# A change to a kernel

A Trainium2 kernel in raw Bass. Each change is traced through the code before it is run; then its result is given, and at the end why.

## The inputs

From the reference program:

~~~python
D_MODEL = 1024
BATCH = 1
SEQ = 512
DEPTH = 2
DEC_BATCH = 8
DEC_SEQ = 1
PAST_LEN = 2048
PAGE_SIZE = 128
PLE_DIM = 256
N_MIXERS = 2
N_A = (DEPTH + 1) // 2
N_B = DEPTH // 2
EPS = 1e-6
ML_HEADS = 4
ML_DV = D_MODEL // ML_HEADS
ML_DK = ML_DV // 2
ML_CHUNK = 64
ML_HK = ML_HEADS * ML_DK
ML_IN = 2 * ML_HK + 2 * D_MODEL + 2 * ML_HEADS
FORGET_BIAS = 3.0
SW_HEADS = 16
SW_KV_HEADS = 4
SW_HD = D_MODEL // SW_HEADS
SW_GROUP = SW_HEADS // SW_KV_HEADS
WINDOW = 128
SW_BLOCK = WINDOW
SW_IN = (SW_HEADS + 2 * SW_KV_HEADS) * SW_HD
ROPE_THETA = 10000.0
D_FF = 2816
CONV_W = 3
kernel_name = "hybrid_mlstm_swa_convffn_decode_step"
_drawn_inputs = setup_inputs
def setup_inputs(seed: int = 0) -> dict:
    key = jax.random.key(seed)
    ks = iter(jax.random.split(key, 32))
    def nrm(shape, scale=1.0):
        return jax.random.normal(next(ks), shape, jnp.float32) * scale
    nbuf = min(WINDOW, PAST_LEN)
    D = D_MODEL
    return {
        "x_prompt": nrm((BATCH, SEQ, D)),
        "x_sample": nrm((DEC_BATCH, DEC_SEQ, D)),
        "p_prompt": nrm((DEPTH, BATCH, SEQ, PLE_DIM)),
        "p_sample": nrm((DEPTH, DEC_BATCH, DEC_SEQ, PLE_DIM)),
        "state_mlstm_C": nrm((N_A, DEC_BATCH, ML_HEADS, ML_DK, ML_DV)),
        "state_mlstm_n": nrm((N_A, DEC_BATCH, ML_HEADS, ML_DK)),
        "state_mlstm_m": nrm((N_A, DEC_BATCH, ML_HEADS)),
        "cache_swa_k": nrm((N_B, DEC_BATCH, nbuf, SW_KV_HEADS, SW_HD)),
        "cache_swa_v": nrm((N_B, DEC_BATCH, nbuf, SW_KV_HEADS, SW_HD)),
        "state_conv": nrm((DEPTH, DEC_BATCH, CONV_W - 1, 2 * D_FF)),
        "g_pre_mix": 1.0 + nrm((DEPTH, D), 0.02),
        "g_post_mix": 1.0 + nrm((DEPTH, D), 0.02),
        "g_pre_ffn": 1.0 + nrm((DEPTH, D), 0.02),
        "g_post_ffn": 1.0 + nrm((DEPTH, D), 0.02),
        "g_ple": 1.0 + nrm((DEPTH, D), 0.02),
        "ml_w_in": nrm((N_A, D, ML_IN), D ** -0.5),
        "ml_b_gate": nrm((N_A, 2 * ML_HEADS), 0.1) + jnp.repeat(jnp.array([0.0, FORGET_BIAS], jnp.float32), ML_HEADS),
        "ml_w_out": nrm((N_A, D, D), D ** -0.5),
        "sw_w_in": nrm((N_B, D, SW_IN), D ** -0.5),
        "sw_sinks": nrm((N_B, SW_HEADS), 0.5),
        "sw_w_out": nrm((N_B, SW_HEADS * SW_HD, D), (SW_HEADS * SW_HD) ** -0.5),
        "ffn_w_up": nrm((DEPTH, D, 2 * D_FF), D ** -0.5),
        "ffn_conv_w": nrm((DEPTH, CONV_W, 2 * D_FF), CONV_W ** -0.5),
        "ffn_conv_b": nrm((DEPTH, 2 * D_FF), 0.02),
        "ffn_w_down": nrm((DEPTH, D_FF, D), D_FF ** -0.5),
        "ple_w_proj": nrm((DEPTH, PLE_DIM, D), PLE_DIM ** -0.5),
        "ple_w_gate": nrm((DEPTH, D, D), D ** -0.5),
    }
def setup_inputs(seed=0):
    import zlib
    import numpy as np
    out = dict(_drawn_inputs(seed))
    spreads = {}
    factors = {'g_post_ffn': 3.377, 'g_ple': 200.0, 'sw_sinks': 8.0}
    for name, (base, spread) in spreads.items():
        noise = np.random.default_rng([zlib.crc32(name.encode()), seed]).standard_normal(out[name].shape)
        drawn = base * np.exp(spread * noise) if base else spread * noise
        out[name] = __import__('jax').numpy.asarray(drawn.astype(out[name].dtype))
    for name, factor in factors.items():
        out[name] = (out[name] * factor).astype(out[name].dtype)
    return out
~~~

## The kernel

This version passes the check below. Parts that the changes do not touch are left out, as marked.

~~~python
from contextlib import ExitStack
import concourse.bass as bass
from concourse import mybir
F32 = mybir.dt.float32
F32R = mybir.dt.float32r
BF16 = mybir.dt.bfloat16
ALU = mybir.AluOpType
ACT = mybir.ActivationFunctionType
AXX = mybir.AxisListType.X
P = 128
D = 1024
KT = D // P
SEQ, DEC = 512, 8
T = SEQ + DEC
HT = T // 2
NL = 2
# ... lines 17 to 25 left out
FT = 22
UP = 2 * FT
DKH = FT // 2
EKT = 2
KMAX = DKH
# ... lines 31 to 45 left out
NRING, NEXTRA = 3, 5
# ... lines 47 to 71 left out
        _last[_slot] = _c
        _c += 1
READ0, YREAD0, ACC0, SUM, MA0 = {}, {}, {}, {}, {}
_r = _y = _a = _n = _m = 0
# ... lines 76 to 84 stand in the diff
        _m += SPLIT
    if _s == "qkv":
        _a += 1 + KT
    for _h in (0, 1) if _s in ("mout", "sout", "down0", "down1") else (0,) if _s == "qkv" else ():
        _n += 1
        SUM[_s, _h] = _n
XSET = {"kv": 0, "mout": KT, "up0": 2 * KT, "ple0": 4 * KT, "qkv": 6 * KT, "sout": 7 * KT, "up1": 7 * KT + 4 * NB + 1,
        "ple1": 9 * KT + 4 * NB + 1}
SQ0 = {"kv": 0, "up0": KT, "ple0": 3 * KT, "up1": 5 * KT, "ple1": 7 * KT}
ADD0 = {"mout": 0, "down0": 2 * KT, "sout": 4 * KT, "down1": 6 * KT}
# ... lines 95 to 101 stand in the diff
C_SEL = 5 * P
C_THREE = C_SEL + NH * P
C_EYE = C_THREE + DEC
C_ALL = C_EYE + DEC * DEC
SSTEP = 40
STOK = 32 * (NH - 1) + DEC
class Chain:
    def __init__(self, eng, sem):
        self.eng, self.sem, self.n = eng, sem, 0
    def did(self, ins):
        ins.then_inc(self.sem, 1)
        self.n += 1
    def link(self, ins):
        self.did(ins)
        self.eng.wait_ge(self.sem, self.n)
def build(nc, g):
    with ExitStack() as ctx:
        def at(name, shape, offset, dt=F32):
            return nc.alloc_sbuf_tensor_at(name, shape, dt, offset=offset)
        def size(shape, width=4):
            n = width
            for s in shape[1:]:
                n *= s
            return (n + 31) // 32 * 32
        class Region:
            def __init__(self, start):
                self.top = start
            def __call__(self, name, shape, dt=F32):
                t = at(name, shape, self.top, dt)
                self.top += size(shape, 2 if dt == BF16 else 4)
# ... lines 132 to 135 left out
        def psum(name, shape):
            return ctx.enter_context(nc.psum_tensor(name, shape, F32))
# ... lines 138 to 143 left out
        blocks = [KMAX] * NRING + [KT] * NEXTRA
# ... lines 145 to 153 left out
        cg = sb("cg", [P, T])
        cv = sb("cv", [P, T])
        rotated = at("rotated", [P, 2, T], sb.top)
        sq = sb("sq", [P, 2, T])
        acc = sb("acc", [P, T])
        rstd = sb("rstd", [P, T])
# ... lines 160 to 171 left out
        ones = const[:, C_ONES:C_ONES + P]
# ... lines 173 to 285 left out
        sums = psum("sums", [P, 2, 512])
# ... lines 287 to 297 left out
        s_fold = sem("pre_squares_added")
        s_raw0 = [sem(f"first_weights_in{c}") for c in range(2)]
        s_high0, s_low0 = sem("first_weights_high"), sem("first_weights_low")
        s_mm, s_read = sem("chunk_done"), sem("tile_read")
        s_eps, s_h = sem("eps_set"), sem("embedding_added")
        s_xh, s_xr, s_sq, s_squ = sem("x_high"), sem("x_ready"), sem("squared"), sem("squares_summed")
        s_acc, s_ss, s_root, s_rootp = sem("acc_done"), sem("sum_ready"), sem("root_ready"), sem("pre_root_ready")
        s_yr, s_dve, s_act = sem("y_read"), sem("dve_step"), sem("act_step")
# ... lines 306 to 349 left out
        def tokens(q):
            return slice(q * HT, (q + 1) * HT)
# ... lines 352 to 405 left out
        def turned(gi):
# ... lines 407 to 413 left out
        def _(sp):
# ... lines 415 to 418 left out
            for c in range(2):
                sp.dma_start(raw[c][:, HALF:2 * HALF], g.weights["kv"][c, :, HALF:2 * HALF]).then_inc(s_raw[c], 16)
# ... lines 421 to 461 left out
        def band_and_sinks(pool):
# ... lines 463 to 482 left out
            for dst, src in ((kc[:, :, :, 0:WINDOW], g.kc_in), (vc[:], g.vc_in)):
                pool.dma_start(dst, src).then_inc(s_cache, 16)
# ... lines 485 to 516 left out
        def _(pool):
# ... lines 518 to 539 left out
            for n in range(NH):
                pool.dma_start(mspread[n], g.m_rows[n:n + 1, :].to_broadcast([P, SEQ])).then_inc(s_mspread, 16)
# ... lines 542 to 594 left out
            for layer in range(NL):
                up, down, ple = f"up{layer}", f"down{layer}", f"ple{layer}"
# ... lines 597 to 614 left out
                if layer == 0:
                    pool.wait_ge(s_mm, CHUNK0["ple0"] + 1 + NEXTRA)
                    nc.gpsimd.memset(qpad[:], 0.0).then_inc(s_qz, 1)
                    for dst, src in ((sinks[:], g.sinks), (cos_t[:], g.cos_t), (sin_t[:], g.sin_t)):
                        pool.dma_start(dst, src).then_inc(s_swc, 16)
# ... lines 620 to 627 left out
                    pool.wait_ge(s_ss, SUM["qkv", 0])
                    nc.gpsimd.memset(acc[:], 0.0).then_inc(s_acc, 1)
# ... lines 630 to 635 left out
        def _(act):
# ... lines 637 to 645 left out
            def root(stage, q, dst):
                act.wait_ge(s_ss, SUM[stage, q])
                nc.scalar.activation(dst[:, tokens(q)], sums[:, q, 0:HT], ACT.Sqrt, bias=eps[:, 0:1],
                                     scale=1.0 / D).then_inc(s_root, 1)
            def pre_root(stage, q):
                act.wait_ge(s_squ, KT + PREROOT[stage, q])
                nc.scalar.activation(rstd[:, tokens(q)], sums[:, q, 0:HT], ACT.Sqrt, bias=eps[:, 0:1],
                                     scale=1.0 / (32 * D if (stage, q) in GROUPED else D)).then_inc(s_rootp, 1)
            def group_sums(stage, q):
                act.wait_ge(s_psum, GROUPED[stage, q])
                nc.scalar.activation(square(stage, q, 0), sums[:, q, 0:HT], ACT.Copy).then_inc(s_psumr, 1)
            def inputs(stage, k, q, layer, norm):
# ... lines 658 to 660 left out
                nc.scalar.activation(square(stage, q, k), h[:, k, tokens(q)], ACT.Square).then_inc(s_sq, 1)
            def y_unit(stage, y, c, q, layer, norm):
# ... lines 663 to 675 left out
                if k >= 2:
                    act.wait_ge(s_acc, acc0 + k - 1)
                nc.scalar.activation(sq[:, k % 2, tokens(q)], src, ACT.Square).then_inc(s_yr, 1)
# ... lines 679 to 706 left out
            nc.scalar.activation(gpart[:], sums[:, 0, 0:HT], ACT.Copy).then_inc(s_gpart, 1)
# ... lines 708 to 779 left out
            def feed_forward(layer, mixer, y, beside):
                up, down, pw, ple = f"up{layer}", f"down{layer}", f"pw{layer}", f"ple{layer}"
                if layer:
                    act.wait_ge(s_out, 16 * STORED_L0)
                for c in range(KT):
                    if c + NRING < KT:
                        high(mixer, c + NRING)
                    if c == KT - 2:
                        load_sqrt()
                    y_unit(mixer, y, c, 0, layer, G_POST_MIX)
                    beside(c)
                root(mixer, 0, cg)
                y_unit(mixer, y, 0, 1, layer, G_POST_MIX)
                y_unit(mixer, y, 1, 1, layer, G_POST_MIX)
                inputs(up, 0, 0, layer, G_PRE_FFN)
                inputs(up, 1, 0, layer, G_PRE_FFN)
                y_unit(mixer, y, 2, 1, layer, G_POST_MIX)
# ... lines 797 to 799 left out
                y_unit(mixer, y, 3, 1, layer, G_POST_MIX)
                high(up, 1)
                inputs(up, 4, 0, layer, G_PRE_FFN)
                y_unit(mixer, y, 4, 1, layer, G_POST_MIX)
# ... lines 804 to 806 left out
                y_unit(mixer, y, 5, 1, layer, G_POST_MIX)
                inputs(up, 7, 0, layer, G_PRE_FFN)
                y_unit(mixer, y, 6, 1, layer, G_POST_MIX)
                y_unit(mixer, y, 7, 1, layer, G_POST_MIX)
                root(mixer, 1, cg)
                pre_root(up, 0)
                for k in range(KT):
# ... lines 814 to 820 stand in the diff
                def hid_high(p):
                    act.wait_ge(s_gated, FT * layer + p + 1)
                    nc.scalar.activation(touch[:], eps[:], ACT.Copy)
                    nc.scalar.activation(hidH[:, p, :], cv[:], ACT.Copy).then_inc(s_hh, 1)
                for c in range(UP):
                    if c > SPLIT:
                        high(*ahead(up, c + 2))
                    r, dst = c % 2, (cg, cv)[c % 2]
                    if r:
                        act.wait_ge(s_cc, UP * layer + c)
                        nc.scalar.activation(cg[:], cg[:], ACT.Silu).then_inc(s_silu, 1)
# ... lines 832 to 836 left out
                    nc.scalar.activation(dst[:], u[:, r, 2:], ACT.Identity, bias=taps[:, r, 3:4],
                                         scale=taps[:, r, 2:3]).then_inc(s_ca, 1)
                hid_high(FT - 1)
                for c in range(COUNT[down] - 2):
                    high(down, c + 2)
# ... lines 842 to 844 left out
                    if c % 2:
                        k = c // 2
                        act.wait_ge(s_mm, CHUNK0[down] + c + 1)
                        src = bank(down, k)[:, :, 0:HT]
                        nc.scalar.activation(halves(y_down[:, k, :]), src, ACT.Copy,
                                             scale=gains[:, layer, G_POST_FFN, k:k + 1])
                        if k >= 2:
                            act.wait_ge(s_acc, ACC0[down] + k)
                        nc.scalar.activation(halves(sq[:, k % 2, :]), src, ACT.Square).then_inc(s_yr, 1)
                high(pw, 0)
                load_sqrt()
                def p_copy(j):
                    for q in range(2):
# ... lines 858 to 861 left out
                        nc.scalar.activation(pwo[:, j, tokens(q)], p_bank(j)[:, q, 0:HT], ACT.Copy).then_inc(s_pwr, 1)
                def ple_input(k, q):
                    inputs(ple, k, q, layer, G_PLE)
                y_unit(down, y_down, KT - 1, 0, layer, G_POST_FFN)
                root(down, 0, cg)
                for k in range(3):
                    ple_input(k, 0)
                high(pw, 1)
# ... lines 870 to 877 stand in the diff
                ple_input(6, 0)
                p_copy(3)
                ple_input(7, 0)
                high(ple, 0)
# ... lines 882 to 884 left out
                ple_input(0, 1)
                group_sums(ple, 0)
                p_copy(6)
                high(ple, 2)
                ple_input(1, 1)
                p_copy(7)
                ple_input(2, 1)
                pre_root(ple, 0)
                ple_input(3, 1)
                for k in range(4, KT):
                    ple_input(k, 1)
                high(ple, 3)
                group_sums(ple, 1)
# ... lines 898 to 904 left out
                def last_sigmoid():
                    for i, piece in enumerate(PIECES):
                        act.wait_ge(s_read, READ0[ple] + KT + i)
                        nc.scalar.activation(sg[3][:, piece], sg[3][:, piece], ACT.Sigmoid).then_inc(s_sig, 1)
                def next_high(c):
                    if layer + 1 < NL:
# ... lines 911 to 913 left out
                        if c >= 2:
                            act.wait_ge(s_acc, ACC0["qkv"] + c)
                        nc.scalar.activation(sq[:, c % 2, :], h[:, c, :], ACT.Square).then_inc(s_psq, 1)
# ... lines 917 to 980 left out
            for c in range(COUNT["qkv"]):
# ... lines 982 to 991 left out
                if c == 0:
                    act.wait_ge(s_ss, SUM["qkv", 0])
# ... lines 994 to 1009 left out
        def _(pe):
# ... lines 1011 to 1019 left out
            def half_product(c, w, x, k, q, out, first, last):
                wh, wl = (t[SLOT[c]][:, w * P:w * P + P] for t in (wH, wL))
                nc.tensor.matmul(out, wh, x[0][:, k, tokens(q)], start=first, stop=False)
                nc.tensor.matmul(out, wh, x[1][:, k, tokens(q)], start=False, stop=False)
                return nc.tensor.matmul(out, wl, x[0][:, k, tokens(q)], start=False, stop=last)
            def weights_ready(c):
                pe.wait_ge(s_low, c + 1)
            def chunk(stage, k0, x, fresh=False, between=lambda k: None):
# ... lines 1028 to 1030 left out
                for k in range(KT):
# ... lines 1032 to 1034 left out
                    if k < KT - 1:
                        between(k)
                mm.then_inc(s_mm, 1)
            def free_after(stage, k0):
                r = READ0[stage]
                if stage == "kv":
# ... lines 1041 to 1048 left out
            def square_group(stage, q, part):
                pe.wait_ge(s_sq, SQ0[stage] + KT * q + 4 * part + 4)
                if part == 0:
                    pe.wait_ge(s_root, ROOT[POST[stage], q])
                for j in range(4):
                    mm = nc.tensor.matmul(sums[32 * j:32 * j + 32, q, 0:HT], ones[:, 0:32], square(stage, q, 4 * part + j),
                                          start=(part == 0), stop=(part == 1), skip_group_check=True)
                if part:
                    mm.then_inc(s_psum, 1)
            def square_sum(stage, q):
                if (stage, q) in GROUPED:
# ... lines 1060 to 1082 stand in the diff
                    j = 2 * (k % 2) + q
                    mm = nc.tensor.matmul(sums[32 * j:32 * j + 32, 0, 0:HT], wg[:, k, :], h[:, k, tokens(q)],
                                          start=(k < 2), stop=(k >= KT - 2), skip_group_check=True)
                return mm
            def first_product(c, k, w, xpart, start=False):
                for q in range(2):
                    nc.tensor.matmul(bank("kv", c)[:, q, 0:HT], w[SLOT[c]][:, k * P:k * P + P], xpart[:, k, tokens(q)],
# ... lines 1090 to 1250 left out
            def mixer_units(stage, q, between):
                for k0 in range(KT):
# ... lines 1253 to 1259 left out
                    if n >= 4:
                        pe.wait_ge(s_yr, YREAD0[stage] + n - 3)
# ... lines 1262 to 1265 left out
                    for k in range(KT):
# ... lines 1267 to 1273 left out
                        if q == 1:
                            between(k0, k)
                    mm.then_inc(s_mm if q else s_ma, 1)
                    if q == 0:
                        between(k0)
            def first_half(stage, c, freed, between=lambda k: None):
                weights_ready(CHUNK0[stage] + c)
                pe.wait_ge(*freed)
                out = bank(stage, c)[:, 0, 0:HT]
                for k in range(KT):
                    if c == 0:
                        pe.wait_ge(s_xr, XSET[stage] + k + 1)
                    mm = half_product(CHUNK0[stage] + c, k, X, k, 0, out, k == 0, k == KT - 1)
                    between(k)
                mm.then_inc(s_ma, 1)
            def second_half(stage, c, k0, k1):
                out = bank(stage, c)[:, 1, 0:HT]
                for k in range(k0, k1):
                    if c == 0:
                        pe.wait_ge(s_xr, XSET[stage] + KT + k + 1)
                    mm = half_product(CHUNK0[stage] + c, k, X, k, 1, out, k == 0, k == KT - 1)
                if k1 == KT:
                    mm.then_inc(s_mm, 1)
# ... lines 1297 to 1303 left out
            def feed_forward(layer, mixer, beside):
                up, down, pw, ple = f"up{layer}", f"down{layer}", f"pw{layer}", f"ple{layer}"
                mixer_units(mixer, 0, beside)
                def between(c, k):
                    if (c, k) == (0, 4):
# ... lines 1309 to 1329 stand in the diff
                d0, hid = CHUNK0[down], (hidH, hidL)
                for k0 in range(KT - 1):
                    for part in range(2):
                        c = d0 + 2 * k0 + part
# ... lines 1334 to 1336 left out
                        if part == 0:
                            if k0 < 2:
                                pe.wait_ge(s_read, READ0[up] + UP - 1 + k0)
                            else:
                                pe.wait_ge(s_yr, YREAD0[down] + k0 - 1)
                        for k in range(DKH):
                            mm = product(c, k, hid, part * DKH + k, bank(down, k0), k == 0 and part == 0,
                                         k == DKH - 1 and part == 1)
                        mm.then_inc(s_mm, 1)
                pe.wait_ge(s_yr, YREAD0[down] + KT - 2)
                for q in range(2):
                    out = bank(down, KT - 1)[:, q, 0:HT]
                    for part in range(2):
# ... lines 1350 to 1352 left out
                        for k in range(DKH):
                            mm = half_product(c, k, hid, part * DKH + k, q, out, k == 0 and part == 0,
                                              k == DKH - 1 and part == 1)
                            if q == 1 and part == 0 and k == 4:
                                y_sum(down, 0)
# ... lines 1358 to 1360 left out
                        mm.then_inc(s_ma, 1)
                pe.wait_ge(s_pr, layer + 1)
                for j in range(KT):
                    c, jj = CHUNK0[pw] + j // 4, j % 4
                    if jj == 0:
                        weights_ready(c)
                    for q in range(2):
                        if j >= 2:
                            pe.wait_ge(s_pwr, 2 * KT * layer + 2 * (j - 2) + q + 1)
# ... lines 1370 to 1376 stand in the diff
                        square_group(ple, 0, 1)
                yd = YREAD0[down]
                square_sum(ple, 0)
                first_half(ple, 0, (s_yr, yd + KT - 1))
                first_half(ple, 1, (s_pwr, 2 * KT * (layer + 1)))
                first_half(ple, 2, (s_pwr, 2 * KT * (layer + 1)))
                for k in range(3):
                    for c in range(SPLIT):
                        second_half(ple, c, k, k + 1)
                square_group(ple, 1, 0)
                square_group(ple, 1, 1)
                for c in range(SPLIT):
                    second_half(ple, c, 3, 4)
                square_sum(ple, 1)
                for c in range(SPLIT):
                    second_half(ple, c, 4, KT)
# ... lines 1393 to 1399 left out
            def turn_values():
# ... lines 1401 to 1407 left out
                for i in range(2):
                    mm = nc.tensor.transpose(sums[0:DEC, 0, i * P:i * P + P], vs[:, i, SEQ:T], ident)
# ... lines 1410 to 1489 left out
            def sample_turn():
                pe.wait_ge(s_spn, 2)
                nc.tensor.transpose(side[:, 0, 0:P], sp[:, 0:P], ident)
                nc.tensor.matmul(side[:, 0, P:2 * P], ones, spd, start=True, stop=True).then_inc(s_spt, 1)
# ... lines 1494 to 1504 left out
            def first_chunks():
# ... lines 1506 to 1517 left out
                pe.wait_ge(s_acc, ACC0["qkv"] + KT + 1)
                pe.wait_ge(s_rootp, PREROOT["ple0", 1])
                for q in range(2):
                    mm = nc.tensor.matmul(sums[:, q, 0:HT], ones, acc[:, tokens(q)], start=True, stop=True)
                mm.then_inc(s_ss, 1)
# ... lines 1523 to 1525 left out
            for c in range(2, COUNT["qkv"]):
# ... lines 1527 to 1542 left out
                chunk("qkv", c, (pxH, pxL), between=attend)
# ... lines 1544 to 1572 left out
        def _(dve):
            chain = Chain(dve, s_dve)
            def low(stage, k):
                c = CHUNK0[stage] + k
                j, n = SLOT[c], depth(c) * P
# ... lines 1578 to 1594 stand in the diff
                nc.vector.scalar_tensor_tensor(out=xL[:, k, tokens(q)], in0=h[:, k, tokens(q)],
                                               scalar=gains[:, layer, norm, k:k + 1],
                                               in1=xH[:, k, tokens(q)].bitcast(F32), op0=ALU.mult, op1=ALU.subtract
                                               ).then_inc(s_xr, 1)
            def residual(post, pre, y, layer, g_pre):
                def step(k, q):
                    n = ADD0[post] + KT * q
                    if k < KT:
                        if n + k >= 2:
                            dve.wait_ge(s_added, n + k - 1)
                        nc.vector.tensor_tensor(update(k), y[:, k, tokens(q)], cg[:, tokens(q)], ALU.mult
                                                ).then_inc(s_update, 1)
                    if 1 <= k <= KT:
                        dve.wait_ge(s_update, n + k)
                        nc.vector.tensor_tensor(h[:, k - 1, tokens(q)], h[:, k - 1, tokens(q)], update(k - 1), ALU.add
# ... lines 1610 to 1613 left out
            def scaled_read(stage, c, dst, rows=P, scale=1.0):
                dve.wait_ge(s_mm, CHUNK0[stage] + c + 1)
                nc.vector.scalar_tensor_tensor(out=halves(dst), in0=bank(stage, c)[0:rows, :, 0:HT], scalar=scale,
                                               in1=halves(rstd[0:rows, :]), op0=ALU.mult, op1=ALU.mult
                                               ).then_inc(s_read, 1)
                dve.wait_ge(s_read, READ0[stage] + c + 1)
            def first_read(stage, c, dst):
                dve.wait_ge(s_ma, MA0[stage] + c + 1)
                nc.vector.tensor_tensor(dst[:, tokens(0)], bank(stage, c)[:, 0, 0:HT], rstd[:, tokens(0)], ALU.mult)
            def second_read(stage, c, dst):
                dve.wait_ge(s_mm, CHUNK0[stage] + c + 1)
                nc.vector.tensor_tensor(dst[:, tokens(1)], bank(stage, c)[:, 1, 0:HT], rstd[:, tokens(1)], ALU.mult
                                        ).then_inc(s_read, 1)
                dve.wait_ge(s_read, READ0[stage] + c + 1)
            def add_unit(stage, c, q):
                dve.wait_ge(s_yr, YREAD0[stage] + KT * q + c + 1)
                dve.wait_ge(s_acc, ACC0[stage] + 1 + KT * q + c)
                nc.vector.tensor_tensor(acc[:, tokens(q)], acc[:, tokens(q)], sq[:, c % 2, tokens(q)], ALU.add
                                        ).then_inc(s_acc, 1)
            def clear_acc():
                nc.vector.memset(acc[:], 0.0).then_inc(s_acc, 1)
# ... lines 1635 to 1641 left out
            nc.vector.tensor_tensor(wg[:, :, 0:2 * NH], gatein[:, 0:GIN].rearrange("p (k m) -> p k m", k=KT),
                                    gains[:, 0, G_PRE_MIX, :].unsqueeze(2).to_broadcast([P, KT, 2 * NH]), ALU.mult
# ... lines 1644 to 1656 left out
            dve.wait_ge(s_sq, KT)
            chain.did(nc.vector.tensor_tensor(squares[:, 0:4, :], squares[:, 0:4, :], squares[:, 4:8, :], ALU.add))
            low("kv", 2)
            dve.wait_ge(s_dve, chain.n)
# ... lines 1661 to 1667 stand in the diff
                    dve.wait_ge(s_gsum, 1)
                    nc.vector.scalar_tensor_tensor(out=halves(cg[0:GROWS, :]), in0=sums[0:GROWS, :, 0:HT], scalar=1.0,
                                                   in1=halves(rstd[0:GROWS, :]), op0=ALU.mult, op1=ALU.mult
                                                   ).then_inc(s_gread, 1)
                    dve.wait_ge(s_gread, 1)
                    dve.wait_ge(s_gb, 16)
                    chain.did(nc.vector.tensor_scalar(ig, cg[0:NH, :], gbias[0:NH, 0:1], None, ALU.add))
                    chain.link(nc.vector.tensor_scalar(fg, cg[GATE2:GATE2 + NH, :],
                                                       gbias[GATE2:GATE2 + NH, 0:1], None, ALU.add))
                    nc.vector.scalar_tensor_tensor(out=ea, in0=fg, scalar=-1.0, in1=fg, op0=ALU.mult, op1=ALU.min
                                                   ).then_inc(s_nabs, 1)
            def running_gates():
                dve.wait_ge(s_const, 16)
                dve.wait_ge(s_ln, 1)
                chain.link(nc.vector.scalar_tensor_tensor(out=fg, in0=fg, scalar=0.0, in1=ea, op0=ALU.min,
                                                          op1=ALU.subtract))
                chain.link(nc.vector.tensor_tensor_scan(out=brow[:], data0=ones[0:NH, 0:1].to_broadcast([NH, SEQ]),
                                                        data1=fg[:, 0:SEQ], initial=0.0, op0=ALU.mult, op1=ALU.add))
            def running_maxima():
                chain.link(nc.vector.tensor_tensor(ig[:, 0:SEQ], ig[:, 0:SEQ], brow[:], ALU.subtract))
                chain.link(nc.vector.tensor_tensor_scan(out=mrow[:], data0=ig[:, 0:SEQ], data1=ig[:, 0:SEQ],
                                                        initial=0.0, op0=ALU.max, op1=ALU.max))
            def shift_rows():
                chain.link(nc.vector.tensor_tensor(brow[:], brow[:], mrow[:], ALU.add))
                dve.wait_ge(s_st, 32)
                chain.link(nc.vector.tensor_tensor(srow[:, 0, :], fg[:, SEQ:T], minit[:], ALU.add))
                chain.did(nc.vector.tensor_copy(mout[:, 0:1], brow[:, SEQ - 1:SEQ]))
                chain.link(nc.vector.tensor_tensor(mout[:, 1:], srow[:, 0, :], ig[:, SEQ:T], ALU.max))
                chain.did(nc.vector.tensor_tensor(srow[:, 0, :], srow[:, 0, :], mout[:, 1:], ALU.subtract))
                chain.did(nc.vector.tensor_tensor(srow[:, 1, :], ig[:, SEQ:T], mout[:, 1:], ALU.subtract))
                nc.vector.tensor_scalar(srow[:, 2, :], mout[:, 1:], -1.0, None, ALU.mult).then_inc(s_rows, 1)
            def turn_blocks(group, n0, n1):
                for n in range(n0, n1):
                    a, b = divmod(n, 4)
                    rows, features = slice(32 * b, 32 * b + 32), slice(32 * a, 32 * a + 32)
                    if group == 0:
                        dst = ktok[rows, :, :, features].rearrange("p j n f -> p n j f")
                        src = kvq[features, 0:NH, 0:SEQ].rearrange("p n (j b t) -> p b n j t", b=4, t=32)[:, b]
                    else:
                        i, m = 4 * group, 2 * (group - 1)
                        dst = vtok[rows, :, m:m + 2, 0:2 * P].rearrange("p j n (h a f) -> p a n h j f", h=2, f=32)[:, a]
# ... lines 1709 to 1712 left out
            def rows_to_columns(out, rows):
                blocks = rows.rearrange("p (j b t) -> p j b t", b=4, t=32)
# ... lines 1715 to 1811 left out
            def denominators(n, pairs=(0, 1)):
                for i in pairs:
# ... lines 1814 to 1820 left out
                    nc.vector.reciprocal(r, r).then_inc(s_den, 1)
# ... lines 1822 to 1832 left out
            for c in range(COUNT["qo"]):
                if c == COUNT["qo"] - 1:
                    dve.wait_ge(s_snum, DEC)
                    nc.vector.tensor_copy(stok[:], sums[0:STOK, 1, 0:DV]).then_inc(s_stok, 1)
# ... lines 1837 to 1865 left out
            def sample_outputs():
# ... lines 1867 to 1872 left out
                dve.wait_ge(s_dve, chain.n)
# ... lines 1874 to 1896 left out
            def feed_forward(layer, mixer, y, beside):
                up, down, pw, ple = f"up{layer}", f"down{layer}", f"pw{layer}", f"ple{layer}"
                for c in range(KT):
                    beside(c)
                    if c + NRING < KT:
                        low(mixer, c + NRING)
                    if c < KT - 1:
                        add_unit(mixer, c, 0)
                dve.wait_ge(s_cw, 32 * (layer + 1))
                for j in range(CW - 1):
                    chain.did(nc.vector.tensor_tensor(prev[:, :, j, :], prev[:, :, j, :],
                                                      convw[:, :, j:j + 1].to_broadcast([P, UP, DEC]), ALU.mult))
                dve.wait_ge(s_dve, chain.n)
# ... lines 1910 to 1916 stand in the diff
                step(2, 0)
                add_unit(mixer, 1, 1)
                step(3, 0)
                step(4, 0)
                add_unit(mixer, 2, 1)
                low(up, 0)
                step(5, 0)
                add_unit(mixer, 3, 1)
                step(6, 0)
                low(up, 1)
                step(7, 0)
                add_unit(mixer, 4, 1)
                step(8, 0)
                step(9, 0)
# ... lines 1931 to 1941 stand in the diff
                low(up, 3)
                pre_one_over(up, 1)
                def read_up(c):
                    if c > 1:
# ... lines 1946 to 1948 left out
                def conv(c):
                    r, dst = c % 2, (cg, cv)[c % 2]
# ... lines 1951 to 1953 left out
                    nc.vector.tensor_tensor(dst[:, SEQ:], dst[:, SEQ:], prev[:, c, 0, :], ALU.add)
                    nc.vector.scalar_tensor_tensor(out=dst[:, 0:SEQ], in0=ur[:, 1:SEQ + 1], scalar=taps[:, r, 1:2],
                                                   in1=dst[:, 0:SEQ], op0=ALU.mult, op1=ALU.add).then_inc(s_c1, 1)
# ... lines 1957 to 1959 left out
                    nc.vector.scalar_tensor_tensor(out=dst[:, 0:SEQ], in0=ur[:, 0:SEQ], scalar=taps[:, r, 0:1],
                                                   in1=dst[:, 0:SEQ], op0=ALU.mult, op1=ALU.add).then_inc(s_cc, 1)
                    if r:
                        dve.wait_ge(s_silu, FT * layer + c // 2 + 1)
                        dve.wait_ge(s_cc, UP * layer + c + 1)
                        nc.vector.tensor_tensor(cv[:], cg[:], cv[:], ALU.mult).then_inc(s_gated, 1)
# ... lines 1966 to 1979 left out
                for c in range(COUNT[down] - 2):
                    low(down, c + 2)
# ... lines 1982 to 1984 left out
                    if c % 2:
                        k = c // 2
                        dve.wait_ge(s_yr, YREAD0[down] + k + 1)
                        dve.wait_ge(s_acc, ACC0[down] + k + 1)
                        nc.vector.tensor_tensor(acc[:], acc[:], sq[:, k % 2, :], ALU.add).then_inc(s_acc, 1)
                low(pw, 0)
                dve.wait_ge(s_yr, YREAD0[down] + KT)
                dve.wait_ge(s_acc, ACC0[down] + KT)
# ... lines 1993 to 2004 stand in the diff
                        low(ple, {1: 0, 3: 1, 4: 2}[k])
                def gate_read(c):
                    (scaled_read if c > 1 else second_read)(ple, c, sg[c % 4])
                pre_one_over(ple, 0)
# ... lines 2009 to 2020 left out
                def embed_square(c):
                    dve.wait_ge(s_psq, c + 1)
                    dve.wait_ge(s_acc, ACC0["qkv"] + c + 1)
                    nc.vector.tensor_tensor(acc[:], acc[:], sq[:, c % 2, :], ALU.add).then_inc(s_acc, 1)
                def gated_sum(c):
# ... lines 2026 to 2031 left out
                    nc.vector.tensor_tensor(h[:, c, :], h[:, c, :], cv[:], ALU.add).then_inc(s_h, 1)
# ... lines 2033 to 2040 left out
                def last_chunk():
# ... lines 2042 to 2055 left out
                    def add(i):
                        piece = PIECES[i]
                        dve.wait_ge(s_side, n + i)
                        nc.vector.tensor_tensor(h[:, c, piece], h[:, c, piece], cv[:, piece], ALU.add).then_inc(s_h, 1)
# ... lines 2060 to 2118 left out
            def turned_values():
# ... lines 2120 to 2124 left out
                nc.vector.tensor_copy(vnew[:], sums[0:DEC, 0, 0:2 * P]).then_inc(s_vtr, 1)
# ... lines 2126 to 2155 left out
            def sample_turn_read():
# ... lines 2157 to 2166 left out
                dve.wait_ge(s_dve, chain.n)
# ... lines 2168 to 2188 left out
            def normalise(gi):
# ... lines 2190 to 2192 left out
                chain.link(nc.vector.reciprocal(sm[:, k, 1, :], sm[:, k, 1, :]))
# ... lines 2194 to 2199 left out
            def turn_read(gi):
# ... lines 2201 to 2203 left out
                n = slice(turned(gi), 3 * P)
# ... lines 2205 to 2220 left out
                if c == 6:
                    dve.wait_ge(s_xh, XSET["sout"] + 4 * NB + 1)
                    nc.vector.tensor_tensor(xL[:, :, SEQ:T], att[:, :, SEQ:T], xH[:, :, SEQ:T].bitcast(F32), ALU.subtract
                                            ).then_inc(s_xr, 1)
# ... lines 2225 to 2231 stand in the diff
                if c == 2:
                    turned_values()
                g = c + 1 - FIRST
                if 1 < g < BESIDE:
# ... lines 2236 to 2302 left out
def kernel(**inputs):
# ... lines 2304 to 2310 left out
    both = lambda x, y: _features(np, np.concatenate([x, y], axis=0))
    hk = NH * P
    gates = 2 * hk + 2 * D + np.arange(2 * NH)
    kv = seq(hk, NH) + seq(2 * hk, KT)
# ... lines 2315 to 2317 left out
    qkv = seq((NQ + NKV) * HD, 2) + seq(NQ * HD, 2) + list(qcols.reshape(KT, P))
# ... lines 2319 to 2326 left out
    for layer in range(NL):
# ... lines 2328 to 2382 left out
    rows = o["newrows"].reshape(NL, P, FT, 2, 2 + DEC).transpose(0, 4, 3, 2, 1).reshape(NL, 2 + DEC, UP * P)
# ... lines 2384 to 2395 left out
~~~

## The check

Each version is built for the chip and then run in the instruction-level simulator with its race detector on. The run must end, and the outputs must be finite and agree with the reference within bounds. A version can fail by a data race, a semaphore race, a deadlock, NaN or inf, wrong values, a read of memory that it has not written, or a refusal by the build. The simulator fills memory that was never written with NaN and refuses most reads of bytes that still belong to an earlier tile. The race detector takes semaphore waits and drains, with what follows from them, as order. Queue order serves between TensorE's matmuls and transposes, except in the row-tile case below; on another engine it does not order a compute instruction's write after an earlier compute instruction's read, whatever the distance. It also counts as data races, when nothing orders them, two engines on one PSUM bank and 32-partition quadrant, reads included; two matmuls from different row tiles of one tiling mode into one bank and quadrant; and two Pool instructions in which different Q7 cores both read or both write the same 16 partitions, the cores being counted from each operand's start partition. A wait on an engine's compute instruction covers its earlier compute instructions. Most reads of SBUF or PSUM bytes last written under another tensor's name are refused, padding included.

## Change 1, to the kernel above

~~~diff
--- before.py
+++ after.py
@@ -76,9 +76,9 @@
 for _s in ORDER:
     READ0[_s], YREAD0[_s], ACC0[_s], MA0[_s] = _r, _y, _a, _m
     if _s in ("mout", "sout"):
-        _y, _a, _m = _y + 2 * KT, _a + 2 * KT, _m + KT
+        _y, _a, _m = _y + 2 * KT, _a + 2 * KT + 1, _m + KT
     elif _s[:4] == "down":
-        _y, _a, _m = _y + KT + 1, _a + KT + 1, _m + 1
+        _y, _a, _m = _y + KT + 1, _a + KT + 2, _m + 1
     elif _s[:2] != "pw":
         _r += COUNT[_s]
     if _s[:2] == "up" or _s[:3] == "ple":
@@ -95,7 +95,8 @@
 ROOT = {("kv", 0): 1, ("mout", 0): 2, ("mout", 1): 3, ("down0", 0): 4, ("down0", 1): 5, ("qkv", 0): 6,
         ("sout", 0): 7, ("sout", 1): 8, ("down1", 0): 9, ("down1", 1): 10}
 PREROOT = {(s, q): 2 * i + q + 1 for i, s in enumerate(("up0", "ple0", "up1", "ple1")) for q in range(2)}
-GROUPED = {sq: n + 1 for n, sq in enumerate(sq for sq in PREROOT if sq[0][:2] != "up" or sq[1])}
+FOLDED = {sq: n + 1 for n, sq in enumerate(sq for sq in PREROOT if sq[0][:2] == "up")}
+GROUPED = {sq: n + 1 for n, sq in enumerate(sq for sq in PREROOT if sq[0][:2] != "up")}
 POST = {"up0": "mout", "ple0": "down0", "up1": "sout", "ple1": "down1"}
 G_PRE_MIX, G_POST_MIX, G_PRE_FFN, G_POST_FFN, G_PLE = range(5)
 C_IDENT, C_ONES, C_CAUSAL, C_BAND = 0, P, 2 * P, 3 * P
@@ -814,7 +815,6 @@
                     inputs(up, k, 1, layer, G_PRE_FFN)
                     if k == 2:
                         high(up, 3)
-                group_sums(up, 1)
                 pre_root(up, 1)
                 high(up, 4)
                 high(up, 5)
@@ -870,8 +870,8 @@
                 y_unit(down, y_down, KT - 1, 1, layer, G_POST_FFN)
                 ple_input(3, 0)
                 p_copy(0)
+                ple_input(4, 0)
                 root(down, 1, cg)
-                ple_input(4, 0)
                 p_copy(1)
                 p_copy(2)
                 ple_input(5, 0)
@@ -1060,23 +1060,16 @@
                     pe.wait_ge(s_psumr, GROUPED[stage, q])
                 else:
                     pe.wait_ge(s_root, ROOT[POST[stage], q])
-                    pe.wait_ge(s_fold, int(stage[2]) + 1)
+                    pe.wait_ge(s_fold, FOLDED[stage, q])
                 nc.tensor.matmul(sums[:, q, 0:HT], ones, square(stage, q, 0), start=True, stop=True).then_inc(s_squ, 1)
             def y_sum(stage, q):
-                whole = q == 0
-                n = KT if q == 0 or stage[:4] == "down" else 2 * KT - 1
+                n = KT + q if stage[:4] == "down" else KT + KT * q
                 pe.wait_ge(s_acc, ACC0[stage] + 1 + n)
                 if q == 0:
                     pe.wait_ge(s_root, ROOT[stage, 0] - 1)
                     if stage[:4] == "down":
                         pe.wait_ge(s_rootp, PREROOT["up" + stage[4], 1])
-                mm = nc.tensor.matmul(sums[:, q, 0:HT], ones, acc[:, tokens(q)], start=True, stop=whole)
-                if whole:
-                    mm.then_inc(s_ss, 1)
-                    return
-                pe.wait_ge(s_yr, YREAD0[stage] + (KT * (q + 1) if stage[:4] != "down" else KT + q))
-                nc.tensor.matmul(sums[:, q, 0:HT], ones, sq[:, (KT - 1) % 2, tokens(q)], start=False, stop=True
-                                 ).then_inc(s_ss, 1)
+                nc.tensor.matmul(sums[:, q, 0:HT], ones, acc[:, tokens(q)], start=True, stop=True).then_inc(s_ss, 1)
             X = (xH, xL)
             def gate_parts(k):
                 for q in range(2):
@@ -1309,21 +1302,19 @@
                         y_sum(mixer, 0)
                 mixer_units(mixer, 1, between)
                 y0 = YREAD0[mixer]
-                first_half(up, 0, (s_yr, y0 + (15 if layer else 13)),
-                           lambda k: y_sum(mixer, 1) if k == 1 else square_sum(up, 0) if k == 3 else None)
+                def norm_sums(k):
+                    if k == 3:
+                        y_sum(mixer, 1)
+                        square_sum(up, 0)
+                first_half(up, 0, (s_yr, y0 + (15 if layer else 13)), norm_sums)
                 first_half(up, 1, (s_yr, y0 + 15))
                 first_half(up, 2, (s_yr, y0 + 16))
-                for k in range(4):
+                for k in range(6):
                     for c in range(SPLIT):
                         second_half(up, c, k, k + 1)
-                square_group(up, 1, 0)
-                square_group(up, 1, 1)
-                for c in range(2):
-                    second_half(up, c, 4, 5)
                 square_sum(up, 1)
-                second_half(up, 2, 4, 5)
                 for c in range(SPLIT):
-                    second_half(up, c, 5, KT)
+                    second_half(up, c, 6, KT)
                 for c in range(SPLIT, UP):
                     free_after(up, c)
                     chunk(up, c, X)
@@ -1370,7 +1361,7 @@
                         for k in range(EKT):
                             mm = half_product(c, EKT * jj + k, (pH, pL), k, q, p_bank(j)[:, q, 0:HT], k == 0, k == EKT - 1)
                         mm.then_inc(s_mm if jj == 3 and q == 1 else s_pw, 1)
-                    if j == 0:
+                    if j == 1:
                         y_sum(down, 1)
                     if j == 5:
                         square_group(ple, 0, 0)
@@ -1578,17 +1569,28 @@
                 dve.wait_ge(s_high, c + 1)
                 nc.vector.tensor_tensor(wL[j][:, 0:n], raw[j][:, 0:n], wH[j][:, 0:n].bitcast(F32),
                                         ALU.subtract).then_inc(s_low, 1)
-            def one_over(stage, q, dst):
+            def invert(rows, scratch):
+                blocks = rows.shape[-1] // 32
+                whole = 32 * blocks
+                blocked, turned = (t[:, 0:whole].rearrange("p (b t) -> p b t", t=32) for t in (rows, scratch))
+                column = turned[:, :, 0:1]
+                chain.did(nc.vector.transpose(turned, blocked))
+                chain.did(nc.vector.reciprocal(rows[:, whole:], rows[:, whole:]))
+                dve.wait_ge(s_dve, chain.n)
+                chain.link(nc.vector.reciprocal(column, column))
+                chain.link(nc.vector.transpose(blocked, column.to_broadcast([P, blocks, 32])))
+            def one_over(stage, q, dst, scratch):
                 dve.wait_ge(s_root, ROOT[stage, q])
-                chain.link(nc.vector.reciprocal(dst, dst))
+                invert(dst, scratch)
             def pre_one_over(stage, q):
                 dve.wait_ge(s_rootp, PREROOT[stage, q])
-                chain.link(nc.vector.reciprocal(rstd[:, tokens(q)], rstd[:, tokens(q)]))
-            def fold_squares(stage, q):
+                invert(rstd[:, tokens(q)], cg[:, tokens(q)])
+            def fold_squares(stage, q, between=lambda: None):
                 dve.wait_ge(s_sq, SQ0[stage] + KT * q + KT)
                 tiles = squares_up[int(stage[2])][:, KT * q:KT * q + KT, :]
                 for n in (4, 2):
                     chain.link(nc.vector.tensor_tensor(tiles[:, 0:n, :], tiles[:, 0:n, :], tiles[:, n:2 * n, :], ALU.add))
+                between()
                 nc.vector.tensor_tensor(tiles[:, 0, :], tiles[:, 0, :], tiles[:, 1, :], ALU.add).then_inc(s_fold, 1)
             def x_low(stage, k, q, layer, norm):
                 dve.wait_ge(s_xh, XSET[stage] + KT * q + k + 1)
@@ -1661,7 +1663,7 @@
             chain.link(nc.vector.tensor_tensor(squares[:, 0:2, :], squares[:, 0:2, :], squares[:, 2:4, :], ALU.add))
             nc.vector.tensor_tensor(squares[:, 0, :], squares[:, 0, :], squares[:, 1, :], ALU.add).then_inc(s_sqadd, 1)
             low("kv", 3)
-            one_over("kv", 0, rstd[:])
+            one_over("kv", 0, rstd[:], cg[:])
             fg, ig, ea = u[0:NH, 0, 0:T], cv[0:NH, :], u[0:NH, 1, 0:T]
             def kv_gates():
                     dve.wait_ge(s_rows0, 2)
@@ -1910,7 +1912,7 @@
                 chain.link(nc.vector.tensor_tensor(prev[:, :, 0, :], prev[:, :, 0, :], prev[:, :, 1, :], ALU.add))
                 add_unit(mixer, KT - 1, 0)
                 step = residual(mixer, up, y, layer, G_PRE_FFN)
-                one_over(mixer, 0, cg[:, tokens(0)])
+                one_over(mixer, 0, cg[:, tokens(0)], rstd[:, tokens(0)])
                 step(0, 0)
                 step(1, 0)
                 add_unit(mixer, 0, 1)
@@ -1931,11 +1933,12 @@
                 low(up, 2)
                 add_unit(mixer, 5, 1)
                 add_unit(mixer, 6, 1)
-                fold_squares(up, 0)
+                fold_squares(up, 0, lambda: add_unit(mixer, KT - 1, 1))
                 dve.wait_ge(s_pad, layer + 1)
-                one_over(mixer, 1, cg[:, tokens(1)])
+                one_over(mixer, 1, cg[:, tokens(1)], rstd[:, tokens(1)])
                 for k in range(KT + 2):
                     step(k, 1)
+                fold_squares(up, 1)
                 pre_one_over(up, 0)
                 for c in range(2):
                     first_read(up, c, u[:, c, 2:])
@@ -1993,12 +1996,17 @@
                 nc.vector.tensor_tensor(acc[:, tokens(0)], acc[:, tokens(0)], sq[:, (KT - 1) % 2, tokens(0)], ALU.add
                                         ).then_inc(s_acc, 1)
                 step = residual(down, ple, y_down, layer, G_PLE)
-                one_over(down, 0, cg[:, tokens(0)])
+                one_over(down, 0, cg[:, tokens(0)], rstd[:, tokens(0)])
                 for k in range(KT + 2):
                     step(k, 0)
+                    if k == 5:
+                        dve.wait_ge(s_yr, YREAD0[down] + KT + 1)
+                        dve.wait_ge(s_acc, ACC0[down] + KT + 1)
+                        nc.vector.tensor_tensor(acc[:, tokens(1)], acc[:, tokens(1)], sq[:, (KT - 1) % 2, tokens(1)], ALU.add
+                                                ).then_inc(s_acc, 1)
                     if k == 6:
                         low(pw, 1)
-                one_over(down, 1, cg[:, tokens(1)])
+                one_over(down, 1, cg[:, tokens(1)], rstd[:, tokens(1)])
                 for k in range(KT + 2):
                     step(k, 1)
                     if k in (1, 3, 4):
@@ -2225,7 +2233,7 @@
             for c in range(COUNT["qkv"]):
                 if c == 0:
                     low("qkv", 2)
-                    one_over("qkv", 0, rstd[:])
+                    one_over("qkv", 0, rstd[:], cg[:])
                 scaled_read("qkv", c, vs[:, c, :] if c < 2 else u[:, c % 2, 0:T], scale=QK_SCALE if c >= 4 else 1.0)
                 if 0 < c < COUNT["qkv"] - 1:
                     low(*ahead("qkv", c + 2))
~~~

### Trace

1. Hunks in order.
- Count tables: `_a` grows by `2 * KT + 1` for mout/sout and by `KT + 2` for down (s_acc).
- `FOLDED` is new; `GROUPED` keeps only the ple stages (s_fold, s_psum, s_psumr).
- ACT: `group_sums(up, 1)` is removed.
- ACT: `ple_input(4, 0)` moves before `root(down, 1, cg)`.
- PE: `square_sum` waits `FOLDED`; `y_sum` becomes one matmul over `acc`, without the `sq` matmul.
- PE: `y_sum(mixer, 1)` and `square_sum(up, 0)` both run at k == 3; the up square groups go; `square_sum(up, 1)` follows six second-half steps.
- PE: `y_sum(down, 1)` moves from j == 0 to j == 1.
- DVE: `invert` (transpose, narrow reciprocal, transpose back) with scratch in cg or rstd; `fold_squares` gains `between`.
- DVE: call sites of `one_over` (kv, mixer 0/1, down 0/1, qkv), the extra accumulator adds, and `fold_squares(up, 1)`.

2. s_acc counts. Mixer: one clear, adds 0..6 and 7 for q = 0, then 0..7 for q = 1: 1 + 8 + 8 = 17, matching `2 * KT + 1`. `y_sum(mixer, 1)` has n = 16 and waits ACC0 + 17. The new `add_unit(mixer, KT - 1, 1)` waits s_yr at YREAD0 + 16 and s_acc at ACC0 + 16, both reachable. Down: clear, seven paired adds, the q = 0 add, the new q = 1 add: 10, matching `KT + 2`. `y_sum(down, 0)` waits +9 and `y_sum(down, 1)` waits +10. The new add waits s_yr at +9, and `_y` for down is KT + 1 = 9. The counts close.

3. s_fold and s_psum. FOLDED is up0/0: 1, up0/1: 2, up1/0: 3, up1/1: 4; DVE folds in that order and the fourth fold is in layer 1. GROUPED is ple0/0: 1, ple0/1: 2, ple1/0: 3, ple1/1: 4, the order in which `square_group(…, 1)` and `group_sums` run. `pre_root` for ("up0", 1) now falls to scale 1/D; its sum is now a full ones product over folded squares, so 1/D is right. s_squ still rises up 0, up 1, ple 0, ple 1. Does `tiles = squares_up[...][:, KT * q:KT * q + KT, :]` coincide with `square(up, 1, k)`? The body of `square` and the declaration are left out; the `KT * q` index stood there already.

4. PSUM banks of `sums`. Each q is one 2 KiB bank. `square_sum(up, 0)` writes bank 0 after `s_root` at `ROOT["mout", 0]` = 2, so after ACT's read. `square_sum(up, 1)` waits `ROOT["mout", 1]` = 3, after the read of bank 1. `y_sum(down, 0)` waits `PREROOT["up" + ..., 1]`, which covers both pre_root reads, and `y_sum(down, 1)` is later on the same PE queue. `square_group(ple, ...)` waits `ROOT[POST[...], q]`. No read is left to collide with a PE write.

5. Deadlock around the mixer norm. PE stops in `first_half(up, 0)` at k == 3 for s_acc +17. That increment is DVE's add inside `fold_squares(up, 0, ...)`, which needs s_sq for eight inputs (ACT `inputs(up, 7, 0)`, before `y_unit(mixer, y, 6, 1)`) and s_yr +16 from `y_unit(mixer, y, 7, 1)`. That unit needs PE's `mixer_units(mixer, 1, ...)`, already past. Then s_fold = 1 follows, PE writes both sums, ACT does `root(mixer, 1, cg)` then `pre_root(up, 0)`, in PE's order. DVE's `one_over(mixer, 1, ...)` gets its root and runs the q = 1 steps.
PE then does second halves k = 0..5, needing s_xr from those steps, and waits s_fold 2. `fold_squares(up, 1)` stands after the steps and needs s_sq for all 16 inputs, which ACT issues before `pre_root(up, 1)`. `low(up, 3)` is later on DVE and PE needs it only at chunk 3. No cycle.

6. Deadlock around the down norm. DVE at k == 5 has run step(5, 0), whose low part for tile 3 needs ACT's `ple_input(3, 0)`; ACT issues that after `y_unit(down, y_down, KT - 1, 1, ...)`, which also supplies s_yr +9. ACT's next items are `p_copy(0)` (PE's j = 0, before the wait at j = 1), `ple_input(4, 0)` (h[4], added in step 5) and `root(down, 1, cg)`.
PE at j = 1 waits s_acc +10, which DVE posts. DVE at step 6 needs `ple_input(4, 0)`, now ahead of the root. At step 7 it needs `ple_input(5, 0)`, behind the root and `p_copy(2)`; PE's j = 2 waits only for `p_copy(0)`. `low(pw, 1)` at k == 6 precedes PE's j = 4. All complete.

7. `invert` arithmetic. For HT = 260: 8 blocks, whole = 256, tail 4; for T = 520: 16 blocks, whole = 512, tail 8. Neither tail is empty. Every `one_over` input comes from a product with `ones`, so all partitions hold the same value per token. The Trainium skill says the VectorE transpose works in independent 32×32 blocks: turned[32g+i, b, 0] = v[32b+i]. Eight columns are inverted for HT = 260, sixteen for T = 520, and transposing the broadcast puts 1/v[32b+i] at column 32b+i on each partition. The grouped ple sums are multiplied by `ones` again before `pre_root`, so they are uniform too.
Operand legality: SBUF fp32, partition start 0, free dimensions in multiples of 32. A broadcast through `to_broadcast` is already an input form on this engine (`convw[:, :, j:j + 1].to_broadcast`), though not visibly for a transpose.

8. Ordering inside `invert`. The transpose reads rows[0:whole]; the first reciprocal touches only rows[whole:], disjoint. `dve.wait_ge(s_dve, chain.n)` covers both. The column reciprocal is linked, then the last transpose is linked. The write of `blocked` follows the first transpose's read through the wait. Only written scratch bytes are read.

9. Scratch in rstd. Are earlier readers of rstd done? The printed readers are DVE reads; `scaled_read` and `second_read` both wait s_read afterwards, so a later DVE write is ordered by a wait. Does ACT's `pre_root(up, 0)` overwrite live scratch? It waits s_squ, hence s_fold, which follows `one_over(mixer, 0)` on DVE; `one_over(mixer, 1)` uses tokens(1), and `pre_root(up, 1)` waits for a fold after it. `pre_root(ple, q)` needs squares of h after the matching down steps. It closes.

10. Scratch in cg. `pre_one_over(up, 0)` writes cg tokens(0); the last reader is step(7, 0), whose s_update is awaited in step(8, 0). `pre_one_over(up, 1)` writes tokens(1) after the awaited q = 1 steps. ACT's next write to cg is the conv at c = 0, which consumes u completed by a `second_read`, behind both inverts; its own waits are left out.
For ple the same awaited steps precede. For qkv, root follows the squares of h after every gated sum, so earlier cg work is behind s_root. For kv, `kv_gates` writes cg only after the linked invert. Whether any left-out tensor shares cg's bytes is not printed.

11. acc and sq reuse. The removed PE read of `sq[:, 1, tokens(q)]` is replaced by DVE adds that precede s_ss, and ACT's `root` waits s_ss before any later sq write of its own. A later clear by DVE follows its wait on `one_over(mixer, 1)` or `one_over(down, 1)`, hence PE's read of acc. The dropped s_yr wait in `y_sum` is implied by s_acc. The down add touches acc tokens(1) while PE reads tokens(0): disjoint.

12. Weighing. No fault was found in counts, order, banks or arithmetic. The riskiest new access is the DVE scratch write into cg in `pre_one_over(up, 1)`, closed by step's `dve.wait_ge(s_update, n + k)` and by its place before the s_read increment. The remaining doubt is the left-out aliasing of cg, rstd and squares_up. The forecast is a pass.

Verdict before the run: it passes the check (chance of passing: 79 in 100).

### Result

The version failed with a data race.

~~~text
PsumBankConflict: PSUM bank conflict (core 0): Activation READ(tile0) and the earlier PE WRITE(tile0) both use PSUM bank 1, partitions 0-31, and nothing orders them: the earlier instruction is PE instruction #4881 and engine Activation is only synchronized with PE instructions through #4862.
Prior Instruction I-7739 :  PE Matmult out=[dt.float32@tile0_set+512:[[1024, 128], [1, 260]]] in=[dt.float32r@pH_78_set+260:[[1040, 128], [1, 260]], dt.float32r@wH0_52_set+256:[[1408, 128], [1, 128]]] start_tensor_calc=True stop_tensor_calc=False tile_size=(128, 128) tile_position=(0, 0) 
Current Instruction I-1505 : ACT Activation wait:S[chunk_done]>=92 out=[dt.float32@y_down_81_set+3900:[[4160, 128], [1, 260]]] in=[dt.float32@tile0_set+512:[[1024, 128], [1, 260]], 0, dt.float32@front_71_set+31:[[216, 128], [1, 1]], 0] func=ActivationFunctionType.Copy 
~~~

## Trying a fix

ACT's read is `y_unit(down, y_down, KT - 1, 1, ...)`: y_down offset 3900 = 7 * 520 + 260, so tile 7, q = 1. The earlier PE write is the `half_product` of j = 1, k = 0, q = 1: wH offset 256 is block 2, pH offset 260 is q = 1. Both use tile0, bank 1. ACT's wait for chunk_done 92 orders its read only after the down product. Formerly `y_sum(down, 1)` at j == 0 also waited s_yr at `YREAD0[down] + KT + 1`, so j = 1 followed that read. Moving the sum to `if j == 1:` puts its wait behind those products. PE must wait for that s_yr count before j = 1. A separate wait keeps the later sum. The up chunks keep their own s_yr waits in `first_half`.

~~~diff
--- before.py
+++ after.py
@@ -1359,4 +1359,6 @@
                         if j >= 2:
                             pe.wait_ge(s_pwr, 2 * KT * layer + 2 * (j - 2) + q + 1)
+                        elif j == 1:
+                            pe.wait_ge(s_yr, YREAD0[down] + KT + 1)
                         for k in range(EKT):
                             mm = half_product(c, EKT * jj + k, (pH, pL), k, q, p_bank(j)[:, q, 0:HT], k == 0, k == EKT - 1)
~~~

The ninth s_yr increment of the down stage sits on the last ACT instruction of that unit, so the wait covers the bank read before it. It stands where the passing version already held PE, between j = 0 and j = 1, and ACT reaches that unit before `p_copy(0)`, so no new cycle appears. Bank 0 is covered by `y_sum(down, 0)`. The remaining risk is a fault in code that ran only after this message, such as scratch use in left-out lines. Chance of passing: 83 in 100.

The patched version passed the check.

The run confirms that the added wait removes the reported conflict and that nothing it hid fails this check; the patched version was not run on a chip. It cures the fault and keeps the later sum. With `elif j == 1:` the q = 0 products wait too, though `y_sum(down, 0)` already covers their bank, so only the q = 1 products need the wait.

## Why change 1 failed

Two engines' accesses to one PSUM bank and quadrant must be ordered by waits or drains, by the check's rule. The old place of `y_sum(down, 1)` supplied that order: its waits ended before the next product began. A chip would be harmed: if PE runs ahead, it overwrites the tile before it is read, and the Trainium skill's PSUM page says overlapping TensorE and ScalarE accesses there raise `PSUM_COLLISION`.

The trace in hindsight. Step 11 fell short: "The dropped s_yr wait in `y_sum` is implied by s_acc." That holds for what follows `y_sum`, but it was assumed that nothing else leaned on the old wait's position. Step 6 walked j = 1 only for deadlock, and step 4 looked only at `sums`; its "No read is left to collide with a PE write" is false for the product banks. Step 12 misjudged the risk: it named the scratch write into cg as the riskiest access and left the remaining doubt to left-out aliasing, while the fault lay in the moved `y_sum(down, 1)`, which the diff shows.

The printed code pointed there. The p-product loop waits s_pwr only for `j >= 2`, so j = 0 and j = 1 rely on earlier waits to free their banks. `first_half(ple, 0, ...)` waits for seven down reads, while `first_half(ple, 1, ...)` and `first_half(ple, 2, ...)` wait for s_pwr. With `sums` holding two of eight banks, at most three two-bank tiles remain, which suggests that the p products share down tile 7's tile. The message settles it: it names tile0, bank 1, for both accesses.

To carry over. When a change drops or delays a wait, list every later access on that engine that now runs without it, and check which accesses of other engines the old wait had ordered before them, PSUM bank reads included.
